# A change to a kernel

A Trainium2 kernel in Tile. Each change is traced through the code before it is run; then its result is given, and at the end why.

## The inputs

From the reference program:

~~~python
D_MODEL = 1024
BATCH = 1
SEQ = 1024
DEPTH = 2
N_MIXERS = 2
HEAD_DIM = 64
MIX_HEADS = 12
MEM_HEADS = 4
MIX_WIDTH = MIX_HEADS * HEAD_DIM
MEM_WIDTH = MEM_HEADS * HEAD_DIM
MEM_TOKENS = 256
MLA_Q_RANK = 384
MLA_KV_RANK = 256
MLA_NOPE_DIM = 64
MLA_ROPE_DIM = 32
MLA_V_DIM = 64
MLA_QK_DIM = MLA_NOPE_DIM + MLA_ROPE_DIM
ROPE_BASE = 10000.0
Q_BLOCK = 128
RWKV_DECAY_RANK = 64
RWKV_A_RANK = 64
RWKV_GATE_RANK = 160
RWKV_GN_EPS = 64e-5
D_FF = 4 * D_MODEL
LN_EPS = 1e-5
RMS_EPS = 1e-6
ALPHA = (2.0 * DEPTH) ** 0.25
BETA = (8.0 * DEPTH) ** -0.25
N_MLA_LAYERS = (DEPTH + 1) // 2
N_RWKV_LAYERS = DEPTH // 2
MLA_IN_COLS = MLA_Q_RANK + MLA_KV_RANK + MLA_ROPE_DIM + MEM_WIDTH
RWKV_TM_COLS = 3 * MIX_WIDTH + RWKV_DECAY_RANK + RWKV_A_RANK + RWKV_GATE_RANK
RWKV_IN_COLS = RWKV_TM_COLS + MEM_WIDTH
kernel_name = "mla_rwkv7_interleaved_deepnorm_memory"
~~~

The reference program's inputs, by name, type and shape:

~~~text
x: float32 [1, 1024, 1024]
mem: float32 [1, 256, 1024]
positions: int32 [1, 1024]
mem_ln_g: float32 [1024]
mem_ln_b: float32 [1024]
w_mem_kv: float32 [1024, 512]
mla_w_in: float32 [1, 1024, 928]
mla_q_norm: float32 [1, 384]
mla_w_q_up: float32 [1, 384, 1152]
mla_kv_norm: float32 [1, 256]
mla_w_kv_up: float32 [1, 256, 1536]
rwkv_w_in: float32 [1, 1024, 2848]
rwkv_mu: float32 [1, 2592]
rwkv_w0: float32 [1, 768]
rwkv_w2: float32 [1, 64, 768]
rwkv_a0: float32 [1, 768]
rwkv_a2: float32 [1, 64, 768]
rwkv_g2: float32 [1, 160, 768]
rwkv_k_k: float32 [1, 768]
rwkv_k_a: float32 [1, 768]
rwkv_r_k: float32 [1, 12, 64]
rwkv_gn_g: float32 [1, 768]
rwkv_gn_b: float32 [1, 768]
w_out: float32 [2, 1024, 1024]
ln1_g: float32 [2, 1024]
ln1_b: float32 [2, 1024]
w_ff1: float32 [2, 1024, 4096]
w_ff2: float32 [2, 4096, 1024]
ln2_g: float32 [2, 1024]
ln2_b: float32 [2, 1024]
~~~

## The kernel

This version passes the check below. Parts that the changes do not touch are left out, as marked.

~~~python
import math
from contextlib import ExitStack
import numpy as np
import concourse.bass as bass
import concourse.tile as tile
from concourse import mybir
from concourse._compat import with_exitstack
F32 = mybir.dt.float32
F32R = mybir.dt.float32r
BF16 = mybir.dt.bfloat16
I32 = mybir.dt.int32
AF = mybir.ActivationFunctionType
ALU = mybir.AluOpType
AX = mybir.AxisListType
PSUM = bass.MemoryType.PSUM
DRAM = bass.MemoryType.DRAM
P = 128
T = 1024
D = 1024
KT = D // P
H = 512
NPAIR = 6
NFF = 4096 // P
NM = 256
CH = 64
# ... lines 26 to 32 left out
_COLS = {}
# ... lines 34 to 51 left out
class Trunk:
    def __init__(self, ctx, tc, a, out):
        self.ctx, self.tc, self.nc, self.a, self.out = ctx, tc, tc.nc, a, out
        nc = self.nc
        pool = lambda name, bufs=1, **k: ctx.enter_context(tc.tile_pool(name=name, bufs=bufs, reuse_waits="tile", **k))
        self.cp = pool("consts")
# ... lines 58 to 61 left out
        self.wr = pool("wraw", 2)
        self.wrs, self.rn = [self.wr], 0
        self.sm = pool("small", 2)
        self.pad(self.sm, 64)
        self.dp = ctx.enter_context(tc.tile_pool(name="scratch", bufs=1, space=DRAM))
        cp = self.cp
# ... lines 68 to 79 left out
        self.Xh, self.Xl = (Halves(*(self.x_tile(part, j) for j in range(2))) for part in "hl")
# ... lines 81 to 83 left out
    def load_split(self, src, shape, pool=None):
        nc = self.nc
        raw = self.raw()
# ... lines 87 to 97 left out
    def split_pair(self, pool=None):
        if pool is None:
            pool = self.wps[self.wn % len(self.wps)]
            self.wn += 1
        return [pool.tile([P, 1024], F32R, name=n, tag=n) for n in ("whi", "wlo")]
    def more_weights(self, stack, name):
        wx = stack.enter_context(self.tc.tile_pool(name=name, bufs=2, reuse_waits="tile"))
        wy = stack.enter_context(self.tc.tile_pool(name=name + "r", bufs=1, reuse_waits="tile"))
        self.wps, self.wrs = [self.wp, wx], [self.wr, self.wr, wy]
# ... lines 107 to 109 left out
    def raw(self):
        self.rn += 1
        return self.wrs[self.rn % len(self.wrs)].tile([P, 1024], F32, name="wraw", tag="wraw")
    def split(self, hi, lo, src):
        h = self.nc.scalar.copy(hi, src)
        l = self.nc.vector.tensor_sub(lo, src, f32(hi))
        return h.ins, l.ins
    def mm3(self, ps, wh, wl, xh, xl, first, last):
        mm = self.nc.tensor.matmul
        mm(ps, wh, xh, start=first, stop=False)
        mm(ps, wh, xl, start=False, stop=False)
        mm(ps, wl, xh, start=False, stop=last)
# ... lines 122 to 130 left out
        for _ in range(3):
# ... lines 132 to 135 left out
    def scale_rows(self, r, g, b, add=None, mul=None):
        (mul or self.nc.gpsimd).tensor_mul(r, r, g)
        (add or self.nc.gpsimd).tensor_add(r, r, b)
# ... lines 139 to 141 left out
    def last_layernorm(self, r, g, b, w, dst):
        nc = self.nc
        y, t = self.row_scale(r)
        A, B = slice(0, 640), slice(640, D)
# ... lines 146 to 165 left out
        for _ in range(3):
# ... lines 167 to 184 left out
        for _ in range(3):
# ... lines 186 to 205 left out
        cs = slice(tt * P, (tt + 2) * P)
# ... lines 207 to 254 left out
        for half in range(2):
# ... lines 256 to 283 left out
        hs = slice(half * H, (half + 1) * H)
# ... lines 285 to 293 left out
        raw = self.raw()[:, cs]
# ... lines 295 to 298 left out
        R, C, S = slice(64, P), slice(64, 96), slice(96, P)
# ... lines 300 to 309 left out
        c1 = 6.28125
# ... lines 311 to 321 left out
    def mla(self):
        nc, a, sm = self.nc, self.a, self.sm
        self.o_d = self.dp.tile([D, T], F32, name="o_d0")
        with ExitStack() as so:
            pool = lambda st, name, bufs=1, **k: st.enter_context(self.tc.tile_pool(name=f"at_{name}", bufs=bufs, reuse_waits="tile", **k))
# ... lines 327 to 335 left out
            with ExitStack() as s:
# ... lines 337 to 364 left out
                    ms = sm.tile([P, 8], F32, name="ms", tag=f"ms{tag}")
# ... lines 366 to 449 left out
                for t in range(KT):
                    ts_ = slice(t * P, (t + 1) * P)
# ... lines 452 to 457 left out
            with ExitStack() as s:
# ... lines 459 to 463 left out
                pst = pool(s, "qpst", 2, space=PSUM)
# ... lines 465 to 467 left out
                for b in range(4):
                    eng = nc.vector if b < 2 else nc.gpsimd
# ... lines 470 to 478 left out
                def project_k(pr):
                    kb = 2 * (pr % 2)
                    wh, wl = self.load_split(kv[:, :, pr * P : (pr + 1) * P], (2, P))
                    for h in range(2):
                        hs = slice(h * H, (h + 1) * H)
# ... lines 484 to 491 left out
                def project_q(pr, h):
                    hs = slice(h * H, (h + 1) * H)
# ... lines 494 to 511 left out
                for u in range(2 * NPAIR):
                    pr, half = u // 2, u % 2
                    qs, kb = nxt, 2 * (pr % 2)
# ... lines 515 to 518 left out
                    for i in range(4 * half, 4 * half + 4):
# ... lines 520 to 523 left out
                        for hds in [(0, 1)] if i < 4 else [(0,), (1,)]:
                            nh = len(hds)
                            w0 = T // nh
# ... lines 527 to 554 left out
                            for g, hd in enumerate(hds):
                                b0 = g * KT // nh
                                for j0 in range(0, i + 1, 4):
                                    jn = min(4, i + 1 - j0)
                                    pt = pst.tile([P, 4, P], F32, name="ps_pt", tag="pt")
# ... lines 560 to 565 left out
                                pts.append(PT[:, b0 : b0 + i + 1, :])
# ... lines 567 to 569 left out
                                nc.tensor.matmul(po[64 * hd : 64 * hd + 64, i4 * P : (i4 + 1) * P], V[:, j, (2 * pr + hd) * 64 : (2 * pr + hd + 1) * 64],
                                                 pts[hd][:, j, :], start=j == 0, stop=j == i)
                        if i4 == 3:
                            (self.put_direct if pr in (0, 1, 2, 5) else put_dram)(pr, i // 4, po)
                for kt in (3, 4, 6, 7):
# ... lines 575 to 581 stand in the diff
        q_d = self.dp.tile([P, 2, T], F32, name="q_d")
        rkv_d = self.dp.tile([NPAIR, 3 * P, T], F32, name="rkv_d")
        w_in = a["w_in1"].rearrange("(k p) f -> p k f", p=P)
        with ExitStack() as so:
            pool = lambda st, name, bufs=1, **k: st.enter_context(self.tc.tile_pool(name=f"rw_{name}", bufs=bufs, reuse_waits="tile", **k))
            cp = pool(so, "c")
# ... lines 588 to 590 left out
            psm = pool(so, "psm", 1, space=PSUM)
            psms = [psm]
            self.pad(cp, 256)
            omu = cp.tile([P, 21], F32, name="omu")
            oka = cp.tile([P, 6], F32, name="oka")
            c0 = _COLS["mu"]
            nc.vector.tensor_scalar(omu, self.vec[:, c0 : c0 + 21], -1.0, 1.0, op0=ALU.mult, op1=ALU.add)
            c0 = _COLS["ka"]
            nc.vector.tensor_scalar(oka, self.vec[:, c0 : c0 + 6], -1.0, 1.0, op0=ALU.mult, op1=ALU.add)
            carry = {}
            def in_proj(w, h):
                hs = slice(h * H, (h + 1) * H)
# ... lines 603 to 704 left out
            def fill(n):
                for _ in range(n):
                    if next(pieces, 0) == 0:
                        break
            with ExitStack() as s:
                ip = pool(s, "lora")
                tp = pool(s, "lt", 3)
                psms.append(pool(s, "psm2", 2, space=PSUM))
                psms.append(psms[-1])
                psl = pool(s, "psl", 3, space=PSUM)
                wl = ip.tile([P, 4, 768], F32, name="wl")
                nc.sync.dma_start(wl, a["w_lora"].rearrange("k p f -> p k f"))
                r32 = lambda name, n=T: ip.tile([P, n], F32R, name=name)
                full = lambda name, bufs=1: tp.tile([P, H], F32, name=name, bufs=bufs)
                Ws = [r32(f"ws{i}", 768) for i in range(5)]
                wt = r32("wt", 768)
                Xs_ = {c: (r32(f"{c}h"), r32(f"{c}l")) for c in ("w", "a", "g")}
                Xg = r32("x32")
                af = pool(s, "aff")
                gb = [af.tile([P, D], F32, name=f"aff{i}") for i in range(2)]
                for i in range(2):
                    nc.sync.dma_start(gb[i], a["rows"][2 + i : 3 + i, :].broadcast_to([P, D]))
# ... lines 727 to 733 stand in the diff
                def low_rank():
                    with ExitStack() as st:
                        for ins in self.anchors:
                            st.enter_context(self.tc.issue_after(ins))
                        for i in (0, 1, 3):
                            w = Ws[i]
# ... lines 740 to 746 left out
                        self.split(Ws[2], Ws[4], wl[:, 2, :])
                for h, m in ((h, m) for h in range(2) for m in range(3)):
# ... lines 749 to 752 left out
                    hs = slice(h * H, (h + 1) * H)
# ... lines 754 to 765 left out
                    else:
# ... lines 767 to 769 left out
                        xt = tp.tile([P, H], F32R, name="xt", bufs=1)
                        nc.scalar.copy(Xg[0:64, hs], x2[0:64, :])
                        nc.scalar.copy(xt[64:P, :], x2[64:P, :])
                        nc.vector.tensor_sub(Xg[64:P, hs], x2[64:P, :], f32(xt[64:P, :]))
                for p in range(NPAIR):
                    pc = slice(p * P, (p + 1) * P)
                    for h in range(2):
                        hs = slice(h * H, (h + 1) * H)
                        for j, bias in enumerate(("w0", "a0", None)):
                            ps = psl.tile([P, H], F32, name="ps_l", tag="l")
                            st = tp.tile([P, H], F32, name="l_st", tag="l_st")
                            if bias:
                                xh, xl = Xs_["wa"[j]]
                                nc.tensor.matmul(ps, Ws[j][:, pc], xh[:, hs], start=True, stop=False)
                                nc.tensor.matmul(ps, Ws[j][:, pc], xl[:, hs], start=False, stop=True)
                                nc.scalar.activation(st, ps, AF.Sigmoid, bias=self.col(bias, p))
# ... lines 786 to 797 stand in the diff
                kp = pool(s, "k")
                lp = pool(s, "ld", 2)
                tp = pool(s, "t")
                up = pool(s, "u", 2)
                psg = pool(s, "psg", 2, space=PSUM)
                psi = pool(s, "psi", 2, space=PSUM)
                psq = pool(s, "psq", 1, space=PSUM)
                psx = pool(s, "psx", 1, space=PSUM)
                A, B = slice(0, 64), slice(64, P)
                HD = ((A, 0), (B, 1))
                cm = kp.tile([P, 8, P], F32, name="cm")
                nc.sync.dma_start(cm.rearrange("p a b -> p (a b)"), a["consts"][:, 1664:2688])
                MM, blk, B16 = (cm[:, i, :] for i in (0, 2, 3))
# ... lines 811 to 830 left out
                def prepare(n):
# ... lines 832 to 836 left out
                    d["N"], d["R"] = (up.tile([P, 2, NC, CH], F32, name=c) for c in "NR")
# ... lines 838 to 934 left out
                def invert(n):
                    d = DU[n]
                    U8 = 2 * NC
                    N = d["N"]
# ... lines 939 to 962 left out
                    d["X"] = X = up.tile([P, 2, NC, CH], F32, name="X")
# ... lines 964 to 981 left out
                def sequence(n):
                    d = DU[n]
                    ark, Rm, bkt, W, X, pC = (d[k] for k in ("ark", "R", "bkt", "W", "X", "pC"))
# ... lines 985 to 988 left out
                    yq = psq.tile([P, 2, NC, CH], F32, name="ps_y", tag="y")
                    first = []
# ... lines 991 to 1036 left out
                def finish(n):
                    d = DU.pop(n)
                    pa, gs = d["pa"], d["gs"]
                    y8 = d["yd"].rearrange("p u c i -> p (u c) i")
                    gt = tp.tile([P, 2, QT], F32, name="gt")
                    nc.sync.dma_start(gt, lo_d[pa : pa + 2].rearrange("u (j i) t -> i u j t", i=P)[:, :, 2, gs])
                    mn = sm.tile([P, 8], F32, name="mn")
                    vr = sm.tile([P, 8], F32, name="vr")
                    nc.vector.tensor_reduce(mn, y8, axis=AX.X, op=ALU.add)
                    nc.vector.tensor_scalar(mn, mn, 1.0 / CH, None, op0=ALU.mult)
                    nc.vector.tensor_sub(y8, y8, mn[:, :, None].broadcast_to([P, 8, CH]))
                    ysq = tp.tile([P, 8, CH], F32, name="ysq", tag="o")
                    nc.scalar.activation(ysq, y8, AF.Square)
                    nc.vector.tensor_reduce(vr, ysq, axis=AX.X, op=ALU.add)
                    nc.vector.tensor_scalar(vr, vr, 1.0 / CH, 64e-5, op0=ALU.mult, op1=ALU.add)
                    rs2 = self.rsqrt(vr, 8, "gn")
                    nc.vector.tensor_mul(y8, y8, rs2[:, :, None].broadcast_to([P, 8, CH]))
                    o = tp.tile([P, 2, QT], F32, name="o", tag="o")
                    for u in range(2):
                        po = psx.tile([64, NC, P], F32, name="ps_yo", tag="x")
                        for c in range(NC):
                            nc.tensor.transpose(po[:, c, :], d["yd"][:, u, c, :], self.ident)
                        for R, hd in HD:
                            j = 2 * (pa + u) + hd
                            nc.scalar.activation(c3(o[R, u, :]), po[:, :, R], AF.Identity, scale=self.col("gng", j)[0:64, :], bias=self.col("gnb", j)[0:64, :])
                    nc.gpsimd.tensor_add(o, o, d["bv"])
                    nc.gpsimd.tensor_mul(o, o, gt)
                    nc.sync.dma_start(self.o_d[pa * P : (pa + 2) * P, gs].rearrange("(u i) t -> i u t", i=P), o)
                N = 2 * NPAIR
# ... lines 1066 to 1088 left out
    def out_part(self, psm, R, tt, nh, ks, wo, first):
        nc = self.nc
        ts_, ns = slice(tt * P, (tt + 1) * P), slice(nh * H, (nh + 1) * H)
        ps = psm.tile([P, H], F32, name="ps_o", tag="mm")
# ... lines 1093 to 1098 left out
    def out_row(self, pso, R, tt, ks, wo, first):
        nc = self.nc
        ts_ = slice(tt * P, (tt + 1) * P)
        ps = pso.tile([P, D], F32, name="ps_o", tag="o2")
        for nh in range(2):
            ns = slice(nh * H, (nh + 1) * H)
            for k, (wh, wl) in zip(ks, wo):
                self.mm3(ps[:, ns], self.Xh[:, k, ts_], self.Xl[:, k, ts_], wh[:, ns], wl[:, ns], k == ks[0], k == ks[-1])
        if first:
# ... lines 1108 to 1110 left out
    def out_and_ff(self, layer, res_src, res_dst, last, R=None):
        nc, a = self.nc, self.a
        n_d = self.dp.tile([T, D], F32, name=f"n_d{layer}")
        h_d = self.dp.tile([7 * NFF // 2 * P, H], F32, name=f"h_d{layer}")
        h_rows = lambda k, p, n=1: h_d[(k * NFF // 2 + p) * P : (k * NFF // 2 + p + n) * P, :]
        A11_, A12_, A22_, S1_, S2_, S3_, S4_ = range(7)
        pool_of = lambda st: lambda name, bufs=1, **k: st.enter_context(self.tc.tile_pool(name=f"{name}{layer}", bufs=bufs, reuse_waits="tile", **k))
        wv = a["w_ff1"][layer].rearrange("(k p) f -> p k f", p=P)
        quad = lambda t: t.rearrange("p (a b) -> p a b", b=P)
# ... lines 1120 to 1126 stand in the diff
            def slot_pair():
                return slot(), slot()
            np_ = s1 = None
            with ExitStack() as s1:
                pool = pool_of(s1)
                np_ = pool("nw")
                tp = pool("tb")
                new = lambda i, dt=F32R: np_.tile([P, 4, T], dt, name=f"N{i}", tag=f"N{i}")
                TB = [tp.tile([P, 4, 1024], F32R, name=f"TB{i}") for i in range(2)]
                blk = lambda t: t.rearrange("p a (b c) -> p (a b) c", c=H)
# ... lines 1137 to 1143 stand in the diff
                    for k in range(4):
                        for i, (x, y) in enumerate(((0, 0), (0, 1), (1, 0))):
                            yield nc.tensor.matmul(ps, A[x][:, k, :], B[y][:, k, :], start=fresh and k == 0 and i == 0,
                                                   stop=k == 3 and i == 2, skip_group_check=True)
# ... lines 1148 to 1165 stand in the diff
                    def norm(tt):
                        self.normalise2(rows_of(tt))
                        nc.sync.dma_start(n_d[tt * P : (tt + 2) * P, :].rearrange("(t p) d -> p t d", p=P), rows_of(tt))
                    def first_half(tt):
                        cs, es, i = span(tt)
                        norm(tt)
                        for q, K in enumerate((K0, K1)):
                            self.columns(rows_of(tt), q, pst, B0[q][i], 2 * layer)
# ... lines 1174 to 1180 stand in the diff
                        split(T3, es, t)
# ... lines 1182 to 1191 stand in the diff
                        region = new
                        for tt in range(KT):
                            nc.sync.dma_start(R[:, tt, :], res_src[tt * P : (tt + 1) * P, :])
                        wo = []
                        for k in range(8):
                            to = (TB[k // 2][:, 2 * (k % 2), :], TB[k // 2][:, 2 * (k % 2) + 1, :]) if k < 4 else slot_pair() if k < 6 else self.split_pair()
                            wo.append(self.load_into(a["w_out"][layer, k * P : (k + 1) * P, :], *to))
# ... lines 1199 to 1208 left out
                    else:
                        K1 = new(0), new(1)
                        region = lambda i: self.x_tile("hl"[i], 1)
                        part, wo = [(6, 0), (7, 1), (4, 2), (5, 3)], self.wo
                        for k, _ in part[2:]:
                            wo.append(self.load_into(a["w_out"][layer, k * P : (k + 1) * P, :], *slot_pair()))
                        for tt in range(KT):
                            if tt == 6:
                                self.fetch_o(4, 2, slice(QT * 3, T))
                                self.fetch_o(5, 3, slice(QT * 3, T))
                            self.out_row(pso, R, tt, range(4), wo, False)
                            if tt % 2:
                                (first_half if tt < 4 else norm)(tt - 1)
                            if tt == 3:
                                ahead(0)
                                ahead(1)
                    s4.close()
# ... lines 1226 to 1237 stand in the diff
                            nc.scalar.copy(c, A)
                            yield from products(B, we[p]["A12"], B21, True)
                            nc.vector.tensor_add(c, c, B)
                            As.append(A)
                            todo.append(p)
                    stream = early()
                    def fill(*counts):
                        def between(g):
# ... lines 1246 to 1296 stand in the diff
                    nc.vector.scalar_tensor_tensor(t, t, 0.0, t, op0=ALU.max, op1=ALU.mult)
                def relu2_act(t, src=None):
                    nc.scalar.activation(t, t if src is None else src, AF.Relu)
                    nc.scalar.activation(t, t, AF.Square)
                def first(p, w):
                    A, B = bank(psB, "ps_f"), bank(psB, "ps_f2")
                    product(A, w["A11"], B11, True)
                    cq.append(slot(F32))
                    c = cq[p][:, 0:H]
                    nc.scalar.copy(c, A)
                    product(B, w["A12"], B21, True)
                    nc.vector.tensor_add(c, c, B)
                    relu2_act(c)
                    store(A11_, p, c)
# ... lines 1311 to 1323 left out
                def final(p, w, A, u, C):
                    c, q = cq[p][:, 0:H], cq[p][:, H:]
                    product(A, w["S4"], B22, False)
                    k, v = buffer(), buffer()
                    relu2_act(k, A)
                    product(C, w["A22"], T4, False)
                    nc.vector.tensor_add(u, u, C)
                    relu2(u)
                    store(A12_, p, u)
                    nc.vector.tensor_add(q, k, q)
                    store(S1_, p, q)
                    nc.vector.tensor_sub(k, c, k)
                    store(S3_, p, k)
                    nc.vector.tensor_sub(c, q, c)
                    store(S2_, p, c)
                    nc.vector.tensor_sub(v, u, c)
                    store(S4_, p, v)
                for p in todo:
                    relu2(cq[p][:, 0:H])
# ... lines 1343 to 1349 stand in the diff
                    m = middle(p, w, A)
                    if held and p < EARLY:
# ... lines 1352 to 1378 stand in the diff
                t = slot(F32)
                nc.sync.dma_start(t, a["rows"][i + j : i + j + 1, :].broadcast_to([P, D]))
# ... lines 1381 to 1524 stand in the diff
        self.split(hi, lo, raw)
        return hi, lo
def pack(inputs):
    f = lambda n: np.ascontiguousarray(inputs[n])
    colz = lambda v, n: np.ascontiguousarray(v.reshape(n, P).T)
    x = f("x")[0]
    vec = np.zeros((P, NCOL), np.float32)
    def put(name, m):
        vec[:, _COLS[name] : _COLS[name] + m.shape[1]] = m
# ... lines 1534 to 1536 left out
    wr = f("rwkv_w_in")[0]
    z96 = lambda m: np.concatenate([m, np.zeros(m.shape[:-1] + (96,), np.float32)], axis=-1)
    cut = lambda m: [m[..., 2304:2432], m[..., 2432:2560], z96(m[..., 2560:2592])]
    rkv = lambda m: [m[..., j * 768 + p * P : j * 768 + (p + 1) * P] for p in range(NPAIR) for j in range(3)]
    w_in1 = np.concatenate(cut(wr) + [wr[:, 2592:2848]] + rkv(wr), axis=-1)
# ... lines 1542 to 1589 left out
    rows = np.stack([f("ln1_g")[0], f("ln1_b")[0], f("ln2_g")[0], f("ln2_b")[0],
# ... lines 1591 to 1607 left out
def kernel(**inputs):
# ... lines 1609 to 1613 left out
    for name, v in packed.items():
        v = np.ascontiguousarray(v)
        arrays[f"in_{name}_dram"] = v
        args.append(nc.dram_tensor(f"in_{name}_dram", v.shape, mybir.dt.from_np(v.dtype), kind="ExternalInput").ap())
    args.append(nc.dram_tensor("out_0_dram", (T, D), F32, kind="ExternalOutput").ap())
# ... lines 1619 to 1622 left out
~~~

## The check

Each version is built for the chip and then run in the instruction-level simulator with its race detector on. The run must end, and the outputs must be finite and agree with the reference within bounds. A version can fail by a data race, a semaphore race, a deadlock, NaN or inf, wrong values, a read of memory that it has not written, or a refusal by the build. The simulator fills memory that was never written with NaN and refuses most reads of bytes that still belong to an earlier tile. Tile gives a tile its slot at its first write; tiles of one tag take their slots in the order in which the code first writes them, while other ready work may be reordered; a deadlock over slots is found when the kernel is built.

## Change 1, to the kernel above

~~~diff
--- before.py
+++ after.py
@@ -575,7 +575,7 @@
                     self.fetch_o(kt)
     def rwkv(self, rows_src):
         nc, a, sm = self.nc, self.a, self.sm
-        res_src = self.dp.tile([T, D], F32, name="x2_d")
+        res_src = rows_src
         NC = QT // CH
         self.o_d = self.dp.tile([D, T], F32, name="o_d1")
         lo_d = self.dp.tile([NPAIR, 3 * P, T], F32, name="lo_d")
@@ -727,7 +727,7 @@
                 def affine(t):
                     x = af.tile([P, D], F32, name="affx", tag="affx", bufs=2)
                     nc.sync.dma_start(x, rows_src[t * P : (t + 1) * P, :])
-                    self.scale_rows(x, *gb)
+                    self.scale_rows(x, *gb, nc.vector, nc.vector)
                     nc.sync.dma_start(res_src[t * P : (t + 1) * P, :], x)
                 ws = {}
                 wx = pool(s, "wx", side="right")
@@ -786,12 +786,12 @@
                             else:
                                 xh, xl = Xs_["g"]
                                 self.mm3(ps, Ws[2][:, pc], Ws[4][:, pc], xh[:, hs], xl[:, hs], True, False)
-                                nc.tensor.matmul(ps, Ws[3][:, pc], Xg[:, hs], start=False, stop=True)
+                                m_l = nc.tensor.matmul(ps, Ws[3][:, pc], Xg[:, hs], start=False, stop=True).ins
                                 nc.vector.tensor_copy(st, ps)
                             nc.sync.dma_start(lo_d[p][j * P : (j + 1) * P, hs], st)
-                    affine(p)
-                for t in (6, 7):
-                    affine(t)
+                    if p < 4:
+                        with self.tc.issue_after(m_l):
+                            affine(4 + p)
                 fill(12)
                 psms[:] = [psm]
             with ExitStack() as s:
@@ -1120,7 +1120,7 @@
         T0, T1 = slice(0, H), slice(H, T)
         with ExitStack() as s:
             pool = pool_of(s)
-            cps = [pool("cp", 2)]
+            cp = pool("cp").tile([P, 2, H], F32, name="cpair")
             pst = pool("pstr", 2, space=PSUM, side="right")
             slp = pool("sl", 4)
             slot = lambda dt=F32R: slp.tile([P, 1024], dt, name="slot", tag="slot")
@@ -1137,7 +1137,7 @@
                 T2, T3 = ([blk(TB[i][:, 2 * j : 2 * j + 2, :]) for i in range(2)] for j in range(2))
                 K0 = self.Xh.t[0], self.Xl.t[0]
                 psA = pool_of(s1)("psA", 2, space=PSUM, side="right")
-                SR, we, EARLY = [], [], 4
+                SR, we, cq, EARLY = [], [], [], 4
                 pin = self.tc.keep_in_program_order
                 bank = lambda p, name: p.tile([P, H], F32, name=name, tag="mm")
                 def products(ps, A, B, fresh):
@@ -1148,18 +1148,54 @@
                 def ahead(p):
                     if not SR:
                         SR.append(region(0))
-                    raw = self.wr.tile([P, 1024], F32, name="wraw", tag="wraw")
+                    cq.append(slot(F32))
+                    raw = cq[p] if p >= 2 else self.wr.tile([P, 1024], F32, name="wraw", tag="wraw")
                     nc.sync.dma_start(quad(raw), wv[:, :, 2 * P * p : 2 * P * p + P])
                     z = SR[0][:, 2 * (p % 2), :], SR[0][:, 2 * (p % 2) + 1, :]
                     self.split(*z, raw)
                     we.append({"A11": [quad(t[:, 0:H]) for t in z], "A12": [quad(t[:, H:]) for t in z]})
+                rawp = pool("traw1")
+                eb = []
+                def blocks(p, pool=None):
+                    raw, w = [], {}
+                    for j in range(2):
+                        t = pool.tile([P, 1024], F32, name="wraw", tag="wraw") if pool else self.raw()
+                        t = t.rearrange("p (k f) -> p k f", k=4)
+                        nc.sync.dma_start(t, wv[:, 4 * j : 4 * j + 4, 2 * P * p : 2 * P * (p + 1)])
+                        raw.append(t)
+                    (a11, a21), (a12, a22) = ((t[:, :, 0:P], t[:, :, P:]) for t in raw)
+                    if p >= EARLY:
+                        wa = slot()
+                        w["A11"] = quad(wa[:, 0:H]), quad(wa[:, H:])
+                        self.split(*w["A11"], a11)
+                    if p >= EARLY:
+                        wb = [t.rearrange("p (k f) -> p k f", k=4) for t in self.split_pair()]
+                        w["A12"], w["A22"] = ([t[:, :, c] for t in wb] for c in (slice(0, P), slice(P, 2 * P)))
+                        self.split(wb[0], wb[1], raw[1])
+                    else:
+                        if p % 2 == 0:
+                            eb.append(self.split_pair())
+                        w["A22"] = [quad(t[:, p % 2 * H : (p % 2 + 1) * H]) for t in eb[-1]]
+                        self.split(*w["A22"], a22)
+                    eng = nc.vector
+                    eng.tensor_add(a22, a21, a22)
+                    eng.tensor_sub(a21, a11, a21)
+                    eng.tensor_sub(a11, a22, a11)
+                    eng.tensor_sub(a12, a12, a11)
+                    z = SR[(p + 1) % 2]
+                    flat = lambda t: t.rearrange("p k f -> p (k f)")
+                    for j in range(2):
+                        self.split(z[:, 2 * j, :], z[:, 2 * j + 1, :], flat(raw[j]))
+                    half = lambda j, i: [z[:, 2 * j + x, :].rearrange("p (k f) -> p k f", k=4)[:, :, i * P : (i + 1) * P] for x in range(2)]
+                    w.update(S1=half(1, 1), S2=half(0, 0), S3=half(0, 1), S4=half(1, 0))
+                    return w
                 with ExitStack() as s2:
-                    xq = pool_of(s2)("xq", 4, side="right")
+                    xq = pool_of(s2)("xq", side="right")
                     s3 = s2.enter_context(ExitStack())
-                    rawp = pool_of(s3)("traw")
+                    rawp0 = pool_of(s3)("traw0")
                     s4 = s2.enter_context(ExitStack())
                     pso = pool_of(s4)("pso", 2, space=PSUM)
-                    B0 = [[rawp.tile([P, 4, 2 * P], F32, name=f"tr{q}{i}") for i in range(2)] for q in range(2)]
+                    B0 = [[p.tile([P, 4, 2 * P], F32, name=f"tr{q}{i}") for i in range(2)] for q, p in enumerate((rawp0, rawp))]
                     split = lambda Z, c, t: self.split(Z[0][:, :, c], Z[1][:, :, c], t)
                     span = lambda tt: (slice(tt * P, (tt + 2) * P), slice(tt % 4 * P, (tt % 4 + 2) * P), tt // 2 % 2)
                     rows_of = lambda tt: R.t[tt // 4][:, tt % 4 : tt % 4 + 2, :]
@@ -1174,7 +1210,7 @@
                             split(K, cs, B0[q][i])
                     def second_half(tt, between):
                         cs, es, i = span(tt)
-                        x0, x1, t = (xq.tile([P, 4, 2 * P], F32, name="xT", tag="xq") for _ in range(3))
+                        x0, x1, t = (xq.tile([P, 4, 2 * P], F32, name=n, tag=n, bufs=b) for n, b in (("x0", 2), ("x1", 1), ("xt", 1)))
                         for q, x in enumerate((x0, x1)):
                             self.columns(rows_of(tt), q, pst, x, 2 * layer, pin, between)
                         nc.vector.tensor_sub(t, x1, x0)
@@ -1182,10 +1218,13 @@
                         nc.vector.tensor_sub(x0, x0, B0[0][i])
                         nc.vector.tensor_sub(t, x1, x0)
                         split(T2, es, t)
+                        def rest():
+                            split(K1, cs, x1)
+                            nc.vector.tensor_sub(B0[1][i], B0[1][i], t)
+                        if tt == 4:
+                            rest()
                         split(K0, cs, x0)
-                        split(K1, cs, x1)
-                        nc.vector.tensor_sub(t, B0[1][i], t)
-                        return es, t
+                        return rest
                     if R is None:
                         K1 = self.Xh.t[1], self.Xl.t[1]
                         R = Halves(new(0, F32), new(1, F32))
@@ -1226,12 +1265,11 @@
                     psB = pool_of(s1)("psB", 4, space=PSUM)
                     cut = lambda t, c: (t[0][:, :, c], t[1][:, :, c])
                     B11, TA, B21, B22 = cut(K0, T0), cut(K0, T1), cut(K1, T0), cut(K1, T1)
-                    As, cq, todo = [], [], []
+                    As, todo = [], []
                     def early():
                         for p in range(EARLY):
                             if p >= 2:
                                 ahead(p)
-                            cq.append(slot(F32))
                             c = cq[p][:, 0:H]
                             A, B = bank(psB, "ps_f"), bank(psA, "ps_f2")
                             yield from products(A, we[p]["A11"], B11, True)
@@ -1246,51 +1284,25 @@
                             for _, m in zip(range(counts[g]), stream):
                                 pin(m)
                         return between
-                    late = [second_half(4, fill(0, 6, 6, 16)), second_half(6, fill(0, 6, 6, 99))]
+                    second_half(4, fill(0, 6, 6, 16))
+                    rest = second_half(6, fill(0, 6, 6, 99))
+                    SR.append(region(1))
+                    w0 = blocks(0, self.wr)
+                    rest()
                     s3.close()
-                    t4p = pool_of(s1)("t4")
-                    T4 = [blk(t4p.tile([P, 2, 1024], F32R, name=f"T4{i}")) for i in range(2)]
-                    for es, t in late:
-                        split(T4, es, t)
-                cps += [pool_of(s)("cq", 4, side="right")] * 2
-                wr2 = pool_of(s)("wr2", 2, side="right")
-                self.wrs = [self.wr, wr2]
-                SR.append(region(1))
-                def blocks(p):
-                    raw, w = [], {}
-                    for j in range(2):
-                        t = self.raw().rearrange("p (k f) -> p k f", k=4)
-                        nc.sync.dma_start(t, wv[:, 4 * j : 4 * j + 4, 2 * P * p : 2 * P * (p + 1)])
-                        raw.append(t)
-                    (a11, a21), (a12, a22) = ((t[:, :, 0:P], t[:, :, P:]) for t in raw)
-                    if p >= EARLY:
-                        wa = slot()
-                        w["A11"] = quad(wa[:, 0:H]), quad(wa[:, H:])
-                        self.split(*w["A11"], a11)
-                    wb = [t.rearrange("p (k f) -> p k f", k=4) for t in self.split_pair()]
-                    w["A12"], w["A22"] = ([t[:, :, c] for t in wb] for c in (slice(0, P), slice(P, 2 * P)))
-                    if p >= EARLY:
-                        self.split(wb[0], wb[1], raw[1])
-                    else:
-                        self.split(*w["A22"], a22)
-                    eng = nc.vector if p < 2 else nc.gpsimd
-                    eng.tensor_add(a22, a21, a22)
-                    eng.tensor_sub(a21, a11, a21)
-                    eng.tensor_sub(a11, a22, a11)
-                    eng.tensor_sub(a12, a12, a11)
-                    z = SR[(p + 1) % 2]
-                    flat = lambda t: t.rearrange("p k f -> p (k f)")
-                    for j in range(2):
-                        self.split(z[:, 2 * j, :], z[:, 2 * j + 1, :], flat(raw[j]))
-                    half = lambda j, i: [z[:, 2 * j + x, :].rearrange("p (k f) -> p k f", k=4)[:, :, i * P : (i + 1) * P] for x in range(2)]
-                    w.update(S1=half(1, 1), S2=half(0, 0), S3=half(0, 1), S4=half(1, 0))
-                    return w
+                    wr2 = pool("wr2", 2)
+                    self.wrs = [self.wr, wr2]
+                t4p = pool("t4", side="right")
+                T4 = [blk(t4p.tile([P, 2, 1024], F32R, name=f"T4{i}")) for i in range(2)]
+                for i in range(2):
+                    split(T4, slice(2 * i * P, 2 * (i + 1) * P), B0[1][i])
+                cring = [cp[:, i, :] for i in range(2)] + [B0[1][i].rearrange("p a b -> p (a b)")[:, j * H : (j + 1) * H] for i in range(2) for j in range(2)]
                 def product(ps, A, B, fresh):
                     for _ in products(ps, A, B, fresh):
                         pass
                 def buffer():
-                    cps.append(cps.pop(0))
-                    return cps[-1].tile([P, H], F32, name="c", tag="c")
+                    cring.append(cring.pop(0))
+                    return cring[-1]
                 def store(k, p, t):
                     nc.sync.dma_start(h_rows(k, p), t)
                 def relu2(t):
@@ -1343,7 +1355,7 @@
                     store(A11_, p, cq[p][:, 0:H])
                 held = None
                 for p in range(NFF // 2):
-                    w = blocks(p)
+                    w = blocks(p) if p else w0
                     A = As[p] if p < EARLY else first(p, w)
                     if held and p >= EARLY:
                         final(*held)
@@ -1352,27 +1364,31 @@
                         final(*held)
                     held = (p, w, A) + m
                 final(*held)
-            self.second_product(layer, res_dst, last, n_d, h_rows, s, pool_of, pst, slot, wr2)
+            self.second_product(layer, res_dst, last, n_d, h_rows, s, pool_of, pst, slot)
             self.wrs = [self.wr]
-    def second_product(self, layer, res_dst, last, n_d, h_rows, s, pool_of, pst, slot, wr2):
+    def second_product(self, layer, res_dst, last, n_d, h_rows, s, pool_of, pst, slot):
         nc, a = self.nc, self.a
         A11_, A12_, A22_, S1_, S2_, S3_, S4_ = range(7)
         pool = pool_of(s)
         N = NFF // 2
         wv = a["w_ff2"][layer].rearrange("(n i p) d -> i p n d", i=2, p=P)
         self.new_x()
-        hs_ = [t[:, i : i + 2, :] for t in self.Xh.t + self.Xl.t for i in (0, 2)]
+        parts = self.Xh.t + self.Xl.t
+        c0, c1 = slice(0, H), slice(H, D)
+        two = lambda t, n=2: t[:, : n * H].rearrange("p (n t) -> p n t", n=n)
+        full = [[two(t[:, i + j, :]) for j in range(2)] for t in parts for i in (0, 2)]
         R = pool("res").tile([P, KT, D], F32, name="R")
-        B_ = pool("dk").tile([P, N, H], F32, name="dk")
+        sd, sw, sy = ExitStack(), ExitStack(), ExitStack()
+        kb = pool("dkb").tile([P, N // 2, H], F32, name="dkb")
+        ka = pool_of(sd)("dka").tile([P, N // 2, H], F32, name="dka")
+        D_ = lambda p, n: (ka if p < N // 2 else kb)[:, p % (N // 2) : p % (N // 2) + n, :]
         psx = pool("psx", 2, space=PSUM)
-        X = [p.tile([P, H], F32, name="ps_y", tag=t) for p, t in ((pst, "tr"), (pst, "tr"), (psx, "x"), (psx, "x"))]
-        sy, sw = ExitStack(), ExitStack()
+        X = [p.tile([P, H], F32, name="ps_y", tag=t) for p, t in ((psx, "x"), (psx, "x"), (pst, "tr"), (pst, "tr"))]
         psy, psz = pool_of(sy)("psy", 2, space=PSUM), pool_of(sy)("psz", 2, space=PSUM, side="right")
         Y = [p.tile([P, H], F32, name="ps_z", tag="y") for p in (psy, psy, psz, psz)]
-        w3 = pool_of(sw)("w3", 4)
-        self.wrs = [self.wr, wr2]
-        c0, c1 = slice(0, H), slice(H, D)
-        two = lambda t, n: t[:, : n * H].rearrange("p (n t) -> p n t", n=n)
+        w3, w4 = pool_of(sw)("w3", 2), pool_of(sw)("w4", 2)
+        w5 = pool("w5", 4, side="right")
+        self.wrs, self.rn = [self.wr, w4], 1
         def rows(i):
             out = []
             for j in range(2):
@@ -1381,144 +1397,141 @@
                 out.append(t)
             return out
         def hidden(k, p, n=2):
-            t = self.raw()
-            nc.sync.dma_start(two(t, n), h_rows(k, p, n).rearrange("(n p) t -> p n t", p=P))
+            t = two(self.raw(), n)
+            nc.sync.dma_start(t, h_rows(k, p, n).rearrange("(n p) t -> p n t", p=P))
             return t
-        def weight(i, j, p, n=2):
-            t = self.raw()
-            nc.sync.dma_start(two(t, n), wv[i][:, p : p + n, j * H : (j + 1) * H])
+        def weight(i, j, p, n=2, t=None):
+            t = two(self.raw(), n) if t is None else t
+            nc.sync.dma_start(t, wv[i][:, p : p + n, j * H : (j + 1) * H])
             return t
-        on = [0]
-        def home():
-            on[0] += 1
-            z = hs_[on[0] % 8]
-            return z[:, 0, :], z[:, 1, :]
-        def operand(t, z=None):
-            z = z or home()
+        def ring(homes):
+            while True:
+                yield from homes
+        def operand(t, home):
+            z = [x[:, : t.shape[1], :] for x in home]
             self.split(*z, t)
             return z
         def block(ps, t, ops, fresh, end):
             last_ = len(ops) - 1
-            for i, (A, B, n) in enumerate(ops):
+            for i, (A, B) in enumerate(ops):
+                n = A[0].shape[1]
                 for u in range(n):
-                    ts_, cs = slice(u * H + t * P, u * H + (t + 1) * P), slice(u * H, (u + 1) * H)
                     for j, (x, y) in enumerate(((0, 0), (0, 1), (1, 0))):
-                        nc.tensor.matmul(ps[t], A[x][:, ts_], B[y][:, cs], start=fresh and i == u == j == 0,
-                                         stop=end and i == last_ and u == n - 1 and j == 2, skip_group_check=True)
-        def product(ps, A, B, n, fresh, end):
-            for t in range(4):
-                block(ps, t, [(A, B, n)], fresh, end)
+                        m = nc.tensor.matmul(ps[t], A[x][:, u, t * P : (t + 1) * P], B[y][:, u, :], start=fresh and i == u == j == 0,
+                                             stop=end and i == last_ and u == n - 1 and j == 2, skip_group_check=True)
+            return m.ins
+        def product(ps, A, B, fresh, end):
+            return [block(ps, t, [(A, B)], fresh, end) for t in range(4)]
         def out(ps, t, tt, cs, fresh):
             r = R[:, tt, cs]
             if fresh:
                 nc.vector.scalar_tensor_tensor(r, r, ALPHA, ps[t], op0=ALU.mult, op1=ALU.add)
             else:
                 nc.vector.tensor_add(r, r, ps[t])
-        steps = [(p, 2) for p in range(0, N, 2)]
-        first = [(0, 1), (1, 1)] + steps[1:]
-        for i, (p, n) in enumerate(first):
-            fresh, end = i == 0, i == len(first) - 1
+        steps = range(0, N, 2)
+        home = ring(full)
+        for i, (p, n) in enumerate([(0, 1), (1, 1)] + [(p, 2) for p in steps[1:]]):
+            fresh, end = i == 0, p == steps[-1]
             if n == 1:
-                t = self.raw()
+                t = two(self.raw())
                 for j, k in enumerate((A11_, A12_)):
-                    nc.sync.dma_start(t[:, j * H : (j + 1) * H], h_rows(k, p))
-                w = self.raw()
-                nc.sync.dma_start(two(w, 2), a["w_ff2"][layer, 2 * p * P : 2 * (p + 1) * P, c0].rearrange("(i p) d -> p i d", p=P))
-                za = operand(t, (slot(), slot()) if i == 0 else None)
-                zb = operand(w, self.split_pair())
-                A1, A2 = ([x[:, c] for x in za] for c in (c0, c1))
-                B1, B2 = ([x[:, c] for x in zb] for c in (c0, c1))
-                nc.vector.tensor_sub(B_[:, p, :], w[:, c1], w[:, c0])
+                    nc.sync.dma_start(t[:, j, :], h_rows(k, p))
+                w = two(self.raw())
+                nc.sync.dma_start(w, a["w_ff2"][layer, 2 * p * P : 2 * (p + 1) * P, c0].rearrange("(i p) d -> p i d", p=P))
+                za = operand(t, [two(slot()) for _ in range(2)] if i == 0 else next(home))
+                zb = operand(w, [two(x) for x in self.split_pair()])
+                (A1, B1), (A2, B2) = ([[x[:, j : j + 1, :] for x in z] for z in (za, zb)] for j in range(2))
             else:
-                ta, tb = hidden(A11_, p), weight(0, 0, p)
-                A1, B1 = operand(ta), operand(tb)
-                tc_, td = hidden(A12_, p), weight(1, 0, p)
-                A2, B2 = operand(tc_), operand(td)
-                nc.vector.tensor_sub(B_[:, p : p + 2, :], two(td, 2), two(tb, 2))
-            product(X, A1, B1, n, fresh, end)
+                A1, B1 = operand(hidden(A11_, p), next(home)), operand(weight(0, 0, p), next(home))
+                A2, B2 = operand(hidden(A12_, p), next(home)), operand(weight(1, 0, p, t=D_(p, 2)), next(home))
+            ms = product(X, A1, B1, fresh, end)
             if end:
                 for t in range(4):
                     out(X, t, t, c0, True)
-            product(Y, A2, B2, n, fresh, end)
+            product(Y, A2, B2, fresh, end)
             if i == 0:
-                g1, b1 = rows(4 * layer)
-                self.wrs = [self.wr, wr2, w3, w3]
+                with self.tc.issue_after(ms[0]):
+                    g1, b1 = rows(4 * layer)
+                self.wrs = [self.wr, w4, w3, w5, w5]
             else:
                 r = R[:, i - 1, :]
-                nc.sync.dma_start(r, n_d[(i - 1) * P : i * P, :])
-                self.scale_rows(r, g1, b1, nc.vector, nc.vector)
+                with self.tc.issue_after(ms[0]):
+                    if i == 1:
+                        weight(1, 0, 0, t=D_(0, 2))
+                    nc.sync.dma_start(r, n_d[(i - 1) * P : i * P, :])
+                    self.scale_rows(r, g1, b1, nc.vector, nc.vector)
         for t in range(4):
             out(Y, t, t, c0, False)
-        for i, (p, n) in enumerate(steps):
-            end = i == len(steps) - 1
+        home = ring(full)
+        for p in steps:
+            end = p == steps[-1]
             t11, t12, t22 = weight(0, 0, p), weight(0, 1, p), weight(1, 1, p)
             nc.vector.tensor_sub(t11, t12, t11)
             nc.vector.tensor_sub(t22, t22, t11)
-            A, B = operand(hidden(S2_, p)), operand(t22)
-            A2, B2 = operand(hidden(S1_, p)), operand(t11)
-            product(X, A, B, n, False, end)
+            A, B = operand(hidden(S2_, p), next(home)), operand(t22, next(home))
+            A2, B2 = operand(hidden(S1_, p), next(home)), operand(t11, next(home))
+            nc.vector.tensor_sub(D_(p, 2), D_(p, 2), t22)
+            product(X, A, B, False, end)
             if end:
                 for t in range(4):
                     out(X, t, t, c1, True)
-            product(Y, A2, B2, n, i == 0, end)
+            product(Y, A2, B2, p == 0, end)
         for t in range(4):
             out(Y, t, 4 + t, c1, True)
-        for i, (p, n) in enumerate(steps):
-            end = i == len(steps) - 1
-            t12, t22 = weight(0, 1, p), weight(1, 1, p)
-            nc.vector.tensor_sub(t12, t22, t12)
-            A, B = operand(hidden(S3_, p)), operand(t12)
-            A2, B2 = operand(hidden(S4_, p)), operand(t22)
-            d = B_[:, p : p + 2, :]
-            nc.vector.tensor_sub(d, d, two(t12, 2))
-            product(X, A, B, n, False, end)
-            if end:
-                for t in range(4):
-                    out(X, t, 4 + t, c1, False)
-            product(Y, A2, B2, n, False, end)
+        for p in steps:
+            product(Y, operand(hidden(S4_, p), next(home)), operand(weight(1, 1, p), next(home)), False, p == steps[-1])
         for t in range(4):
             out(Y, t, t, c1, False)
         sy.close()
-        sw.close()
-        self.wrs = [self.wr, wr2]
-        pst = pool("pstr2", 2, space=PSUM)
-        if last:
-            g2, b2 = rows(2 + 4 * layer)
-            homes = [home() for _ in hs_]
-            groups = [[q] for q in steps[:4]] + [steps[4:]]
-        else:
-            op = pool("op", 2)
-            pair = lambda: [x[:, i, :] for x in [op.tile([P, 2, 1024], F32R, name="op", tag="op")] for i in range(2)]
-            homes = [self.split_pair(), self.split_pair(), (slot(), slot()), (slot(), slot()), pair(), pair()]
-            groups = [[q] for q in steps[:5]] + [steps[5:]]
-        m = 0
+        pst = pool("pstr2", 2, space=PSUM, side="right")
+        g2, b2 = rows(2 + 4 * layer)
+        def affine(tt):
+            self.scale_rows(R[:, tt, :], g2, b2, nc.vector, nc.vector)
+            nc.sync.dma_start(res_dst[tt * P : (tt + 1) * P, :], R[:, tt, :])
         def finish(tt):
             if last and tt == KT - 1:
                 self.last_layernorm(R[:, tt, :], g2, b2, self.raw(), res_dst[tt * P : (tt + 1) * P, :])
             elif last:
                 self.normalise(R[:, tt, :])
-                self.scale_rows(R[:, tt, :], g2, b2, nc.vector if tt >= 6 else None)
-                nc.sync.dma_start(res_dst[tt * P : (tt + 1) * P, :], R[:, tt, :])
+                affine(tt)
             elif tt % 2:
                 r = R[:, tt - 1 : tt + 1, :]
                 self.normalise2(r)
                 self.to_T(r, tt - 1, pst, 1)
-                nc.sync.dma_start(res_dst[(tt - 1) * P : (tt + 1) * P, :].rearrange("(t p) d -> p t d", p=P), r)
-        for i, g in enumerate(groups):
-            end = i == len(groups) - 1
-            ops = []
-            for p, n in g:
-                A = operand(hidden(A22_, p), homes[m % len(homes)])
-                B = operand(B_[:, p : p + 2, :].rearrange("p n t -> p (n t)"), homes[(m + 1) % len(homes)])
-                m += 2
-                ops.append((A, B, n))
-            for t in range(4):
-                block(X, t, ops, False, end)
-                if end:
-                    out(X, t, 4 + t, c0, True)
-                    finish(4 + t)
-            if not end and i < 4:
-                finish(i)
+                if tt >= 4:
+                    nc.sync.dma_start(res_dst[(tt - 1) * P : (tt + 1) * P, :].rearrange("(t p) d -> p t d", p=P), r)
+        if not last:
+            home = ring([[t[:, 2 * j : 2 * j + 2, T // 2 :] for j in range(2)] for t in parts])
+        for i, p in enumerate(steps):
+            t12, t22 = weight(0, 1, p), weight(1, 1, p)
+            nc.vector.tensor_sub(t12, t22, t12)
+            product(X, operand(hidden(S3_, p), next(home)), operand(t12, next(home)), False, p == steps[-1])
+            if 1 <= i < 5:
+                finish(i - 1)
+        for t in range(4):
+            out(X, t, 4 + t, c1, False)
+        k = 4 if last else 6
+        ops = []
+        for i, p in enumerate(steps):
+            if i == 4 and not last:
+                sw.close()
+                sd.close()
+                self.wrs = [self.wr, w5, w5]
+                op = pool("op", 4)
+            z = [next(home) if i < k or last else [op.tile([P, 2, H], F32R, name=n, tag=n) for n in ("oph", "opl")] for _ in range(2)]
+            A, B = operand(hidden(A22_, p), z[0]), operand(D_(p, 2), z[1])
+            if i < k:
+                product(X, A, B, False, False)
+                if not last and 1 <= i < 5:
+                    affine(i - 1)
+            else:
+                ops.append((A, B))
+        for t in range(4):
+            block(X, t, ops, False, True)
+            out(X, t, 4 + t, c0, True)
+            finish(4 + t)
+        sw.close()
+        sd.close()
     def load_into(self, src, hi, lo):
         raw = self.raw()
         self.nc.sync.dma_start(raw, src)
~~~

### Trace

1. The hunks in order.
 - `rwkv`: `res_src` becomes `rows_src`, so DRAM rows are rescaled in place.
 - `affine`: both row operations move to `nc.vector`; the call runs for rows 4 to 7 only, under `issue_after(m_l)`.
 - `out_and_ff`: `cp` becomes one [P,2,H] tile.
 - `ahead`: it takes `cq[p]` and uses it as raw buffer for p>=2.
 - `blocks`: moved earlier, with pairs shared through `eb`.
 - `traw` splits into `traw0`/`traw1`; `xq` gets tags x0 (2), x1 (1), xt (1).
 - `second_half`: defers `rest`.
 - `T4` and `wr2` move, and `cring` replaces the pools of `buffer()`.
 - `second_product`: `dk` splits into `dka`/`dkb`, pools w4/w5 appear, X banks swap, the S4 loop goes before S3, homes are reshaped, and `finish`/`affine`/`op` are rearranged.

2. In-place rows. Are all eight rows affine exactly once? In layer 0 (`last` false) `finish` stores pairs only `if tt >= 4`, normalised but not scaled. Rows 0..3 are stored by `affine(i - 1)` for i=1..4, with g2,b2 = `rows(2)`. In `rwkv`, `affine(4 + p)` for p=0..3 covers rows 4..7 with `a["rows"][2 + i ...]`, the same two vectors. Each row is scaled once. The store of `x` depends on its load through `x`, so the in-place write follows the read. No other read of `rows_src` is printed; unseen lines are not judged.

3. `m_l` is a PE instruction, bound in the j=2 branch before use. The block traces DMA and Vector work, so the edges, kept for `ins`'s own engine, can add little; all such edges point back to an earlier instruction. No cycle arises. `ms[0]` from `block` is the same kind.

4. `cq` taken early: does `slot` (4 buffers) deadlock? In layer 1 `ahead(0)` runs at tt==3 while four `slot_pair` halves still serve `out_row`. For p<2 the raw comes from `self.wr`, so `cq[0]` is first written by `nc.scalar.copy(c, A)` in `early`, after the `out_row` code. First writes then run cq0, cq1, cq2 (raw DMA), cq3, the order of the calls. For p=2 `c` overwrites the raw's first half after `self.split(*z, raw)` has read it, a write-after-read that Tile tracks. At p=4, `wa` takes cq0's slot and `cq[4]` takes cq1's; `final(0)` and `final(1)` precede both.

5. `blocks` for p<4 no longer sets A12 or A11. The removed version set A12 there without writing its tile, and only A22 was split. The early products use `we[p]`, and `final` reads S4 and A22. `eb`: p=0 fills columns 0:512 and p=1 512:1024 of one pair; p=2 takes a new pair before `final(1)`, so two pairs are live, as the old per-p scheme already needed.

6. `second_half`. At tt=4, x1 and xt must be free before tt=6 writes them in their single buffers. `if tt == 4: rest()` performs their last reads (`split(K1, cs, x1)` and the subtract) inside the call, which settles it. x0 has two buffers. At tt=6, `rest()` comes after `blocks(0, self.wr)`, which writes `SR[1]`. In layer 0 that is tag N1, the slot of `R.t[1]`; its last printed reads are the transposes of `second_half(6)` and the `n_d` stores, all earlier. K1's last columns are wanted only by B22, after `rest`. The early products take T0 columns.

7. T4: B0[1][i] now holds B0[1]-t in place. `slice(2 * i * P, 2 * (i + 1) * P)` gives 0:256 and 256:512, equal to `es` for tt=4 and 6. `rawp` belongs to s1, so s3.close() frees only `traw0`; B0[1] survives for `cring`.

8. `cring` holds 2 + 4 = 6 areas, reused without a fresh tile. Can `k` overwrite a live `u`? The body of `middle` is left out. With one `buffer()` in it the sequence is u0 u1 k0 v0 u2 k1 v1 u3: u1 (area 1) returns at u3, after `final(1)`. Later k2 v2 k3 v3 u4 sits on areas 2,3,4,5,0, leaving u3 in area 1 intact. The three-entry rotation removed also fits three requests per p. Store reads are tracked per region.

9. Space, per partition. First product: traw 16 + xq 16 = 32 KiB before and now; afterwards traw1 8 + wr2 8 + t4 16 = 32, against t4 16 + cq 8 + wr2 8. Second product: res 32 + dk 32 + w3 8 + w4 8 + w5 16 = 96, against 32+32+16+8+8 = 96. `op` is 4 x 2 tags x 4 = 32 KiB in place of w3+w4+dka. Left pools close w4, w3, dka, in stack order; PSUM stays 2+2+2+2 banks, and `pstr2` takes psz's place.

10. Second-product algebra. Old D: b21-b11, then minus (b22-b12). New: D loaded as b21, then minus t22 = b22-b12+b11: equal. p=0,1 have no load in the split first two trips; `weight(1, 0, 0, t=D_(0, 2))` at i==1 fills both. D_ indices p%8 with even p never cross ka/kb. Trips are (0,1),(1,1),(2,2)...(14,2), nine, so rows 0..7 of R load at i=1..8, before `out(X...)` at p=14.

11. Accumulators. Y: fresh S1T1, out to rows 4+t, then S4B22 added, out to rows t. X: A11B11, +S2, out; +S3, out; +A22 D, out. S3 and S4 touch different banks, so their exchange leaves the sums as they were. Rows 0..3 are complete before `finish(0)` in the S3 loop.

12. Homes. Does `to_T` in `finish(1)`/`finish(3)` get overwritten by operands? It writes tokens 0..511; for layer 0 the ring from S3 on is `t[:, 2*j:2*j+2, T//2:]`, columns 512..1023 only. i=6,7 use `op`: four tiles per tag, four buffers. `finish(5)` and `finish(7)` write columns 512.. after those products. For `last`, four ops need eight distinct homes and `full` has eight. At i==4 p=8, so `kb` is read and `ka` is dead when `sd.close()` runs.

13. Raw rings: five positions over 2+2+2+4 buffers; the largest step takes five raws, one per position, w5 twice. g1,b1 and later g2,b2 fit the four slots.

14. Weighing: no printed line yields a fault. The riskiest new access is the operand write into X beside the finished transposes, closed by `T // 2 :` in the ring; next is `cring`, whose margin depends partly on left-out `middle`. The forecast is a pass.

Verdict before the run: it passes the check (chance of passing: 83 in 100).

### Result

The version passed the check.

## Why change 1 passed

A near version produced NaN or inf:

~~~text
NonfiniteError: x2_d_9785 has 131072 nan elements, 100%
~~~

From that version to this one:

~~~diff
--- before.py
+++ after.py
@@ -576,5 +576,5 @@
     def rwkv(self, rows_src):
         nc, a, sm = self.nc, self.a, self.sm
-        res_src = self.dp.tile([T, D], F32, name="x2_d")
+        res_src = rows_src
         NC = QT // CH
         self.o_d = self.dp.tile([D, T], F32, name="o_d1")
~~~

Row coverage is the delicate place. In `rwkv`, `affine` now runs only under `if p < 4:` as `affine(4 + p)`, so it scales and stores rows 4 to 7. Rows 0 to 3 are scaled and stored at the end of the preceding layer by `affine(i - 1)` in `second_product`, into `res_dst`. `res_src = rows_src` lets both halves meet in one DRAM tensor (the call that passes the preceding layer's `res_dst` as `rows_src` is not printed): rows 0 to 3 arrive finished, and rows 4 to 7 are loaded, scaled and written back in place. The store depends on its load through `x`.

The near version differs only there: it keeps `self.dp.tile([T, D], F32, name="x2_d")`. `affine` then fills row tiles 4 to 7 of `x2_d`, and no printed line writes tiles 0 to 3. Memory that was never written is NaN in the simulator. The message gives 131072 NaN elements, 100%, which is 128 x 1024: exactly one row tile. It names `x2_d`; the failing instruction is likely the residual load of one of tiles 0 to 3, but `rwkv`'s reader of `res_src` is in left-out lines. The rule comes from the check and the code: a load from a float32 DRAM tile that the kernel fills, such as `x2_d`, needs every row that it reads written first.

On a chip. No chip run of this version is shown, and a pass in the simulator leaves that open.

The trace in hindsight. The forecast was right. Step 2 decided it, counting rows 0 to 3 from `affine(i - 1)` and rows 4 to 7 from `affine(4 + p)`; it did not say that a separate `x2_d` would leave tiles 0 to 3 empty, and step 14 ranked the operand homes as riskier.

Step 10 is false in "rows 0..7 of R load at i=1..8, before `out(X...)` at p=14": p=14 is i=8, where row 7's load follows `out(X, t, t, c0, True)` in the code. That call needs only rows 0 to 3, loaded at i=1 to 4.

Step 5 is false in two details. The removed `blocks` did not set `A11` for p<4 either, and `A12` shared its pair of tiles with the `A22` that was split, so only its own columns stayed unwritten.

Step 11 leaves out Y's first product, A12 with B21, and the `out(X, t, t, c0, True)` that comes before S2 is added.

Step 12 is false in placing `finish(5)` after the products of i=6 and 7: it runs after `block` for t=1, before t=2 and t=3. Their operands sit in `op`, so the write to the X columns does not touch them.

Step 8 rests on a guess of one `buffer()` in the left-out `middle`. The pass settles that doubt for the simulated run only.

To carry over. When a change makes a loop produce only some rows of a DRAM tensor, list who writes each remaining row, and check that it is the same tensor the reader uses.
